# A change to a kernel

A Trainium2 kernel in raw Bass. Each change is traced through the code before it is run; then its result is given, and at the end why.

## The inputs

From the reference program:

~~~python
D_MODEL = 1024
BATCH = 1
SEQ = 256
DEPTH = 2
N_EVEN = (DEPTH + 1) // 2
N_ODD = DEPTH // 2
D_A = D_MODEL // 2
A_CONV = 3
D_B = D_MODEL // 2
POOL_WINDOWS = (2, 4, 8, 16)
POOL_GROUPS = len(POOL_WINDOWS)
POOL_GC = D_B // POOL_GROUPS
EV_IN = 3 * D_A + D_B
EV_MIX = D_A + D_B
D_C = D_MODEL // 2
HEAD_DIM = 64
H_C = D_C // HEAD_DIM
Q_BLOCK = 128
D_D = D_MODEL // 2
D_CONV = 31
OD_IN = 3 * D_C + H_C + 2 * D_D
OD_MIX = D_C + D_D
D_FF = int(math.ceil((8 * D_MODEL / 3) / 256) * 256)
ALPHA = (2.0 * DEPTH) ** 0.25
BETA = (8.0 * DEPTH) ** -0.25
LN_EPS = 1e-5
ATTN_HEADS = 8
ATTN_WIDTH = ATTN_HEADS * HEAD_DIM
GLA_HEADS = 4
GLA_DK = 64
GLA_DV = 128
GLA_K_WIDTH = GLA_HEADS * GLA_DK
GLA_V_WIDTH = GLA_HEADS * GLA_DV
GLA_GATE_RANK = 16
GLA_TAU = 16.0
GLA_CHUNK = 64
MIX_WIDTH = ATTN_WIDTH + GLA_V_WIDTH
IN_WIDTH = 3 * ATTN_WIDTH + 2 * GLA_K_WIDTH + 2 * GLA_V_WIDTH + GLA_GATE_RANK
D_FF_2 = -(-8 * D_MODEL // (3 * 256)) * 256
ROPE_THETA = 500000.0
def setup_inputs(seed=0):
    out = dict(first_inputs(seed))
    for name, value in second_inputs(seed + 1).items():
        if name != "x":
            out[name + "_2"] = value
    return out
def setup_inputs(seed=0):
    import zlib
    import numpy as np
    out = dict(_drawn_inputs(seed))
    spreads = {}
    factors = {'od_cn_b': 3.993}
    for name, (base, spread) in spreads.items():
        noise = np.random.default_rng([zlib.crc32(name.encode()), seed]).standard_normal(out[name].shape)
        drawn = base * np.exp(spread * noise) if base else spread * noise
        out[name] = __import__('jax').numpy.asarray(drawn.astype(out[name].dtype))
    for name, factor in factors.items():
        out[name] = (out[name] * factor).astype(out[name].dtype)
    return out
~~~

## The kernel

This version passes the check below. Parts that the changes do not touch are left out, as marked.

~~~python
from contextlib import ExitStack
import concourse.bass as bass
from concourse import mybir
ALU = mybir.AluOpType
ACT = mybir.ActivationFunctionType
AX_X = mybir.AxisListType.X
F32 = mybir.dt.float32
F32R = mybir.dt.float32r
I32 = mybir.dt.int32
P = 128
D = 1024
SEQ = 256
NT = SEQ // P
KD = D // P
CH = 512
D_FF = 2816
FC = 256
NC = D_FF // FC
KF = D_FF // P
HALF = D // 2
# ... lines 21 to 24 left out
HEADS = 8
# ... lines 26 to 28 left out
TAPS = 31
ROPE_HALF = 8
ROPE_THETA = 500000.0
RANK = 16
GLA_H = 4
# ... lines 34 to 39 left out
PAD = 16
LAYERS = ("even", "odd", "hyb", "hyb")
# ... lines 42 to 44 left out
COLS = (EV_COLS, OD_COLS, HY_COLS, HY_COLS)
OD_F = 1536
HY_LOW = 3072
GATES = 8
TINY = {1: (0, GATES), 2: (GATES, RANK), 3: (GATES + RANK, RANK)}
TINY_W = GATES + 2 * RANK
LEVELS = (128, 64, 32, 16, 8, 4, 2, 1)
C_IDENT = 0
C_ONE = C_IDENT + P
C_CAUSAL = C_ONE + 1
# ... lines 55 to 57 left out
C_LEVEL = C_SIN + NT * ROPE_HALF
C_POOL = C_LEVEL + (len(LEVELS) - 1) * P
N_CONST = C_POOL + len(WINDOWS) * PAD
# ... lines 61 to 67 stand in the diff
def shape_constants():
    import numpy as np
    c = np.zeros((P, N_CONST), np.float32)
# ... lines 71 to 96 left out
        self.sem, self.per, self.layers = sem, per, layers
    def at(self, layer, i):
        return self.layers.index(layer) * self.per + i + 1
class Chain:
    def __init__(self, eng, sem):
        self.eng, self.sem, self.n = eng, sem, 0
    def step(self, ins):
        self.n += 1
        ins.then_inc(self.sem, 1)
        return self.n
    def settle(self, n=None):
        self.eng.wait_ge(self.sem, self.n if n is None else n)
# ... lines 109 to 116 left out
def blocks_kernel(nc, a, out):
    ctx = ExitStack()
    with ctx:
        top = [1280]
        def place(name, shape, dt, at=None):
            size = 4
            for n in shape[1:]:
                size *= n
            if at is None:
                at = top[0]
                top[0] += (size + 31) // 32 * 32
            return nc.alloc_sbuf_tensor_at(name, list(shape), dt, offset=at), at
        raw, _ = place("raw", [P, N_RAW, 2 * CH], F32)
        w_hi, _ = place("w_hi", [P, N_W, 2 * CH], F32R)
        w_lo, _ = place("w_lo", [P, N_W, 2 * CH], F32R)
        x, _ = place("x", [P, NT, D], F32)
        a_hi, at_a = place("a_hi", [P, KD, SEQ], F32R)
        a_lo, _ = place("a_lo", [P, KD, SEQ], F32R)
        h_hi, at_h = place("h_hi", [P, KF, SEQ], F32R)
        h_lo, at_hl = place("h_lo", [P, KF, SEQ], F32R)
        rows, at_rows = place("rows", [P, 3, D], F32)
# ... lines 138 to 146 stand in the diff
        glu, _ = place("glu", [P, 2, NT, FC], F32)
        assert top[0] <= nc.SBUF_PARTITION_SIZE_BYTES, top[0]
        tiny_raw, _ = place("tiny_raw", [P, KD, TINY_W], F32, at_s)
        prow, _ = place("prow", [N_ROWS, HALF], F32, at_s + 4096)
        squares, _ = place("squares", [P, D], F32, at_s)
        Y_LO = KF - KD
        at_m = at_h + KD * SEQ * 4
        def scratch(name, shape, slot):
            return place(name, shape, F32, int(at_m + 4096 * slot))[0]
# ... lines 156 to 158 left out
        qT, _ = place("qT", [P, 4, SEQ], F32, at_hl + Y_LO * SEQ * 4)
        kT, _ = place("kT", [P, 4, SEQ], F32, at_h)
        p_v = scratch("p_v", [P, NT, CH], 2)
        y_tok = scratch("y_tok", [P, NT, CH], 6)
        N_PROBS = 4
        probs = late("probs", [P, N_PROBS, 3 * P], 0)
        probsT = late("probsT", [P, 2, 3 * P], 6144)
        o_bias, _ = place("o_bias", [P, HEADS, 3 * P], F32, at_rows + 4 * D)
        cum_rows = nc.dram_tensor("cum_rows", (GATES, SEQ), F32, kind="Internal").ap()
# ... lines 168 to 177 left out
        e_u, _ = place("e_u", [P, 4, PAD + SEQ], F32, at_h)
        e_sA, _ = place("e_sA", [P, 4, PAD + SEQ], F32, at_hl + Y_LO * SEQ * 4)
        e_edge, _ = place("e_edge", [P, 4, PAD], F32, at_hl + (Y_LO + 5) * SEQ * 4)
        PADT = TAPS - 1
        o_d1 = scratch("o_d1", [P, NT, CH], 3)
        o_d2 = scratch("o_d2", [P, NT, CH], 4)
        o_pad = scratch("o_pad", [P, 4, PADT + SEQ], 3)
        o_acc = scratch("o_acc", [P, 4, SEQ], 5)
# ... lines 186 to 191 stand in the diff
        g_qkT = scratch("g_qkT", [P, 4, SEQ], 3)
        g_v = scratch("g_v", [P, NT, CH], 4)
        g_r = scratch("g_r", [P, NT, CH], 5)
        g_o = scratch("g_o", [P, NT, CH], 0)
# ... lines 196 to 202 stand in the diff
        ident = const[:, C_IDENT:C_IDENT + P]
        bn = stat[:, 0:24].rearrange("p (t h s) -> p t h s", t=NT, h=2)
        mv = stat[:, 24:28].rearrange("p (t s) -> p t s", t=NT)
# ... lines 206 to 220 left out
        ps = ctx.enter_context(nc.psum_tensor("ps", [P, 8, CH], F32))
        acc, tb = ps[:, 0:4, :], ps[:, 4:8, :]
        IN_BANK = ((0, 2), (1, 3))
        FFN_BANK = ((0, 2), (6, 7), (1, 3))
        FFN_BUF = (0, 1, 0)
        NA = [len(c) for c in COLS]
        U_A, U_B, U_C, U_D, u = [], [], [], [], 0
# ... lines 228 to 237 left out
        def out_at(l, c, t):
            return 2 * sum(NA[:l]) + (2 * t + c if c < 2 else 2 * c + t) + 1
# ... lines 240 to 250 left out
        hyb = [2, 3]
        def stage(name, per, layers=None):
            return Stage(sem(name), per, every if layers is None else layers)
        raw_in = [sem(f"raw_in{i}") for i in range(N_RAW)]
        x_in = [[sem(f"x_in{t}_{h}") for h in range(2)] for t in range(NT)]
        const_in, prow_in, params_in, rows_in, out_done = sem("const_in"), sem("prow_in"), sem("params_in"), sem("rows_in"), sem("out_done")
        w_high, w_low, w_used = sem("w_high"), sem("w_low"), sem("w_used")
        acc_done = sem("acc_done")
        a_out = sem("a_out")
# ... lines 260 to 271 left out
        x_ready = stage("x_ready", NT, bounds)
        act_step, dve_step, pool_step = sem("act_step"), sem("dve_step"), sem("pool_step")
        set_up, tiny_high, params_turned, params_out = sem("set_up"), sem("tiny_high"), sem("params_turned"), sem("params_out")
        tiny_done = sem("tiny_done")
# ... lines 276 to 282 stand in the diff
        o_fourth = stage("o_fourth", 1, [1])
        o_conv, o_back, o_spread, o_scaled = stage("o_conv", 1, [1]), stage("o_back", NT, [1]), stage("o_spread", NT, [1]), stage("o_scaled", NT, [1])
        o_normed, o_silu = stage("o_normed", NT, [1]), stage("o_silu", NT, [1])
        roped = stage("roped", 1, hyb)
        qk_turned, q_out, k_out = stage("qk_turned", 4, attn), stage("q_out", 2, attn), stage("k_out", 2, attn)
        logits, lows, weighed = stage("logits", HEADS, attn), stage("lows", HEADS, attn), stage("weighed", HEADS, attn)
        p_turned, attended = stage("p_turned", HEADS, attn), stage("attended", HEADS, attn)
        p_even, p_odd_a, p_odd_v = stage("p_even", HEADS // 2, attn), stage("p_odd_a", HEADS // 2, [1]), stage("p_odd_v", HEADS // 2, hyb)
        shared = stage("shared", NT, attn)
        a_spread, a_scaled, a_normed = (stage(n, NT, hyb) for n in ("a_spread", "a_scaled", "a_normed"))
        y_turned, y_high, y_low = stage("y_turned", 4, attn), stage("y_high", 4, attn), stage("y_low", 4, attn)
        l_sum, l_out, z_done, z_out, z_log = (stage(n, 1, hyb) for n in ("l_sum", "l_out", "z_done", "z_out", "z_log"))
# ... lines 295 to 298 left out
        g_done, g_spread, g_rooted, g_normed = stage("g_done", NT, hyb), stage("g_spread", 1, hyb), stage("g_rooted", 1, hyb), stage("g_normed", NT, hyb)
# ... lines 300 to 303 left out
        def w_ffn(l):
            if l < 2:
                both = a["ffn_w_in"][l].rearrange("(k p) (h c n) -> h p k c n", p=P, h=2, n=FC)
# ... lines 307 to 329 left out
        def heads(ap, n):
            return ap.rearrange("p (h d) -> p h d", h=n)
# ... lines 332 to 354 left out
        def level_rows(h):
            return slice(GLA_DK * (h % 2), GLA_DK * (h % 2 + 1)), h // 2
# ... lines 357 to 407 left out
        def _(pe):
# ... lines 409 to 456 left out
            def out_units(l, units, t, halves=(0, 1)):
                for i in units:
                    k = out_order(l)[i]
                    if t == 1 and i == turn_after(2 * l):
                        turn_x(2 * l + 1, 0)
                    mm = rows_unit(Unit(U_B[l] + i), h_hi[:, k, :], h_lo[:, Y_LO + k, :], i == 0, i == KD - 1, (t,), halves)
                    if t == 1:
                        mm.then_inc(w_used, 1)
                    elif i == KD - 1:
                        mm.then_inc(acc_done, 1)
            def down(l):
# ... lines 468 to 475 left out
                for t in range(NT):
                    for k in range(joint, KF):
# ... lines 478 to 481 left out
                        mm = rows_unit(Unit(U_D[l] + k), h_hi[:, k, :], h_lo[:, k, :], False, k == KF - 1, (t,))
# ... lines 483 to 486 left out
            def turn_x(kk, t):
# ... lines 488 to 491 left out
                src = nbuf[:, :] if kk > 0 and pre[kk - 1] else x[:, t, :]
# ... lines 493 to 499 left out
            def turn_blocks(bank, src, col, st):
# ... lines 501 to 504 left out
                tr.then_inc(st.sem, 1)
            def turn_tile(bank, src, st):
                for b in range(4):
                    tr = nc.tensor.transpose(ps[:, bank, P * b:P * (b + 1)], src[:, P * b:P * (b + 1)], ident)
                tr.then_inc(st.sem, 1)
            def tiny(l, bank, st):
                c0, w = TINY[l]
                pe.wait_ge(tiny_done, 1)
                o = tb[0:w, bank, 0:SEQ]
                for k in range(KD):
                    wh, wl = tiny_hi[:, k, c0:c0 + w], tiny_lo[:, k, c0:c0 + w]
                    nc.tensor.matmul(o, wh, a_hi[:, k, :], start=(k == 0), stop=False)
# ... lines 517 to 522 stand in the diff
                    for b in range(4):
                        tr = nc.tensor.transpose(tb[:, 3, N_ROWS * b:N_ROWS * (b + 1)], prow[:, P * b:P * (b + 1)],
                                                 ident[0:N_ROWS, 0:N_ROWS])
                    tr.then_inc(params_turned, 1)
                if (c, q) == (2, 0):
                    pe.wait_ge(a_out, out_at(0, 1, 1))
# ... lines 529 to 533 left out
                if (c, q) == (3, 0):
                    pe.wait_ge(a_out, out_at(0, 2, 1))
# ... lines 536 to 538 left out
            def even_rest():
# ... lines 540 to 542 left out
                for i in range(2):
                    for g in range(2 * i, 2 * i + 2):
                        mm = nc.tensor.matmul(tb[:, i, SEQ * (g % 2):SEQ * (g % 2 + 1)], w_grp[:, g, :], e_pool[:, g, :],
# ... lines 546 to 559 left out
            def odd_hook(c, q):
# ... lines 561 to 566 left out
                if (c, q) == (3, 2):
                    pe.wait_ge(o_fbiased.sem, o_fbiased.at(1, 0))
                    pe.wait_ge(a_out, out_at(1, 2, 1))
                    turn_qk(1, 0)
                if (c, q) == (4, 1):
                    pe.wait_ge(a_out, out_at(1, 3, 1))
                    pe.wait_ge(q_out.sem, q_out.at(1, 1))
                    turn_qk(1, 1)
            def odd_rest():
# ... lines 576 to 604 stand in the diff
                            mm = nc.tensor.matmul(tb[:, 2, SEQ * b:SEQ * (b + 1)], w_up[:, l - 2, P * b:P * (b + 1)], g_lowT[:, :],
                                                  start=True, stop=True)
                        mm.then_inc(z_done.sem, 1)
                    if (c, q) == (1, 3):
                        pe.wait_ge(a_out, out_at(l, 0, 1))
# ... lines 610 to 621 left out
            def level(l, n):
                if n:
                    pe.wait_ge(g_scaled.sem, g_scaled.at(l, n - 1))
# ... lines 625 to 634 stand in the diff
                            ks, qs, at, w = g_x[r, 1, b, 0:P], g_x[r, 1, b, P:SEQ], far_at(h) % 2, P
                        else:
                            ks, at, w = g_x[r, n % 2, b, tok], kept_at(h, t) % 4, P // 2
                            qs = right(ks, LEVELS[n - 1])
                        mm = nc.tensor.matmul(tb[:, h % 2, w * at:w * (at + 1)], ks, qs, start=True, stop=True)
                mm.then_inc(g_pair.sem, 1)
            def hyb_rest(l):
                attention(l)
                pe.wait_ge(y_low.sem, y_low.at(l, 0))
                out_units(l, range(2), 0, (1,))
                pe.wait_ge(shared.sem, shared.at(l, 0))
# ... lines 646 to 654 left out
            def linear_values(l):
                pe.wait_ge(g_kept.sem, g_kept.at(l, NL))
                pe.wait_ge(a_out, out_at(l, NA[l] - 1, 1))
                for t in range(NT):
                    for h in range(GLA_H):
# ... lines 660 to 662 left out
                        mm = nc.tensor.matmul(acc[:, 1 + 2 * t, cols], g_att[:, kept_at(h, t), :], g_v[:, t, cols],
# ... lines 664 to 668 left out
            def pair_logits(l, j):
                if j:
                    pe.wait_ge(lows.sem, lows.at(l, 2 * j - 1))
                for i in range(2):
                    r = slice(HD * i, HD * (i + 1))
                    nc.tensor.matmul(tb[:, i, 0:P], qT[r, j, 0:P], kT[r, j, 0:P], start=True, stop=True)
                for i in range(2):
                    r = slice(HD * i, HD * (i + 1))
                    nc.tensor.matmul(tb[:, i, P:3 * P], qT[r, j, P:SEQ], kT[r, j, :], start=True,
                                     stop=True).then_inc(logits.sem, 1)
            def head_turn(l, h):
                pe.wait_ge(weighed.sem, weighed.at(l, h))
                if h >= 2:
                    pe.wait_ge(p_out(l, h).sem, p_out(l, h).at(l, h // 2 - 1))
                for i in range(3):
                    tr = nc.tensor.transpose(tb[:, 2 + h % 2, P * i:P * (i + 1)], probs[:, h % N_PROBS, P * i:P * (i + 1)], ident)
                tr.then_inc(p_turned.sem, 1)
            def head_values(l, h):
                pe.wait_ge(p_out(l, h).sem, p_out(l, h).at(l, h // 2))
                cols = slice(HD * h, HD * (h + 1))
                pT = probsT[:, h % 2, :]
                nc.tensor.matmul(acc[:, 0, cols], pT[:, 0:P], p_v[:, 0, cols], start=True, stop=True)
                nc.tensor.matmul(acc[:, 2, cols], pT[:, P:2 * P], p_v[:, 0, cols], start=True, stop=False)
                nc.tensor.matmul(acc[:, 2, cols], pT[:, 2 * P:3 * P], p_v[:, 1, cols], start=False,
                                 stop=True).then_inc(attended.sem, 1)
            def fourth_block(taps):
                for k in taps:
                    pe.wait_ge(o_diagonal.sem, o_diagonal.at(1, k))
                    nc.tensor.matmul(acc[:, 3, 0:SEQ], o_diag[:, k % N_DIAG, :], o_pad[:, 3, k:k + SEQ], start=(k == 0),
                                     stop=(k == TAPS - 1)).then_inc(o_tapped.sem, 1)
            def attention(l):
                pe.wait_ge(q_out.sem, q_out.at(l, 1))
# ... lines 701 to 725 stand in the diff
                    pe.wait_ge(ready.sem, ready.at(l, t))
                    turn_tile(y_part(l, first + t)[2], src[:, t, :], y_turned)
            def turn_ffn(l, c, buf):
                pe.wait_ge(glu_done, glu_at(l, c, 1))
                if not isinstance(c, int) or c > 0:
# ... lines 731 to 767 left out
        def _(act):
# ... lines 769 to 775 left out
            def feed(n):
                for u in range(fed[0], min(n, U_END)):
                    high(Unit(u))
                fed[0] = max(fed[0], min(n, U_END))
# ... lines 780 to 794 left out
                def settle(before):
                    if pre[k]:
                        act.wait_ge(spread2.sem, spread2.at(k, before))
                    elif not is_ln[k]:
                        act.wait_ge(squared.sem, squared.at(k, before))
# ... lines 800 to 824 left out
            def chunk_out(l, c, t):
                tile_done(act, t, l, "A", c)
                bank, f = acc[:, IN_BANK[c % 2][t], :], ACT.Copy
# ... lines 828 to 838 left out
            def even_step(c):
                if c == 1:
# ... lines 841 to 844 left out
                    for i in range(2):
                        nc.scalar.activation(e_cT[:, 2 * i:2 * i + 2, :], blocks(i), ACT.Copy).then_inc(e_act.sem, 1)
                if c == 2:
                    for i in range(2):
                        act.wait_ge(e_turned.sem, e_turned.at(0, 4 + i))
                        nc.scalar.activation(e_u[:, 2 * i:2 * i + 2, PAD:], blocks(i), ACT.Copy).then_inc(e_act.sem, 1)
            def even_rest():
                for g in range(4):
                    act.wait_ge(e_turned.sem, e_turned.at(0, 6 + g // 2))
                    nc.scalar.activation(h_hi[:, 4 + g, :], tb[:, g // 2, SEQ * (g % 2):SEQ * (g % 2 + 1)], ACT.Copy,
                                         scale=pcol[:, g, R_PSCALE:R_PSCALE + 1]).then_inc(e_high.sem, 1)
                for i in range(2):
                    act.wait_ge(e_dve.sem, e_dve.at(0, 2 + i))
# ... lines 858 to 864 stand in the diff
                    nc.scalar.activation(o_f[:, 0, :], tb[0:GATES, 2, 0:SEQ], ACT.Identity,
                                         bias=fbias[:, 0:1]).then_inc(o_fbiased.sem, 1)
                    log_sigmoid_part(o_f[:, 0], o_f[:, 1], o_f[:, 2], o_f[:, 3], o_fbiased, o_soft, 1)
                    act.wait_ge(o_turned.sem, o_turned.at(1, 1))
                    for i in range(2):
                        nc.scalar.activation(o_pad[:, 2 * i:2 * i + 2, PADT:], blocks(i), ACT.Copy).then_inc(o_padded.sem, 1)
                if c == 2:
                    act.wait_ge(o_fcum.sem, o_fcum.at(1, 0))
                    act.dma_start(cum_rows, o_f[:, 1, :]).then_inc(cum_kept, 16)
                if c == 3:
                    q_part(1)
# ... lines 876 to 882 stand in the diff
                    k_part(1)
            def log_sigmoid_part(z, z_abs, e, soft, ready, done, l):
                act.wait_ge(ready.sem, ready.at(l, 0))
                chain.step(nc.scalar.activation(z_abs, z, ACT.Abs))
# ... lines 887 to 890 left out
            def odd_rest():
                attention(1)
                for slot, col, row in norm_rows(2)[1:]:
                    act.dma_start(rows[:, slot, col:col + row.shape[0]], row.partition_broadcast(P)).then_inc(rows_in, 16)
                act.wait_ge(o_tapped.sem, o_tapped.at(1, TAPS - 1))
# ... lines 896 to 898 left out
                for t in range(NT):
                    act.wait_ge(y_turned.sem, y_turned.at(1, 2 + t))
                    for b in range(4):
                        ins = nc.scalar.activation(o_y[:, t, b, :], tb[:, t, P * b:P * (b + 1)], ACT.Silu,
                                                   scale=pcol[:, b, R_CNG:R_CNG + 1], bias=pcol[:, b, R_CNB:R_CNB + 1])
                        if b < 3:
                            chain.step(ins)
                    ins.then_inc(o_silu.sem, 1)
# ... lines 907 to 916 stand in the diff
                        col = 2 * (l - 2) + b
                        ins = nc.scalar.activation(g_z[:, b, :], tb[:, 2, SEQ * b:SEQ * (b + 1)], ACT.Identity,
# ... lines 919 to 949 left out
            def linear_squares(l):
                for t in range(NT):
                    act.wait_ge(g_done.sem, g_done.at(l, t))
                    for h in range(GLA_H):
                        ins = nc.scalar.activation(nbuf[:, CH * t + P * h:CH * t + P * (h + 1)],
                                                   acc[:, 1 + 2 * t, GLA_DV * h:GLA_DV * (h + 1)], ACT.Square,
                                                   accum_out=g_ssq[:, t, h:h + 1])
                ins.then_inc(g_spread.sem, 1)
# ... lines 958 to 961 left out
            def diagonals(taps):
                for k in taps:
                    if k >= N_DIAG:
                        act.wait_ge(o_tapped.sem, o_tapped.at(1, k - N_DIAG))
                    nc.scalar.activation(o_diag[:, k % N_DIAG, :], ident, ACT.Copy,
                                         scale=pcol[:, 3, R_DW + k:R_DW + k + 1]).then_inc(o_diagonal.sem, 1)
            def k_part(l):
                for i in range(2):
                    act.wait_ge(qk_turned.sem, qk_turned.at(l, 2 + i))
                    nc.scalar.activation(kT[:, 2 * i:2 * i + 2, :], blocks(2 + i), ACT.Copy).then_inc(k_out.sem, 1)
            def turned_weights(l, h):
                act.wait_ge(p_turned.sem, p_turned.at(l, h))
                if h >= 2:
                    act.wait_ge(attended.sem, attended.at(l, h - 2))
                nc.scalar.activation(probsT[:, h % 2, :], tb[:, 2 + h % 2, 0:3 * P], ACT.Copy).then_inc(p_out(l, h).sem, 1)
            def weights(l, h):
                at = h % N_PROBS
                act.wait_ge(lows.sem, lows.at(l, h))
                for t, part in enumerate((slice(0, P), slice(P, 3 * P))):
                    ins = nc.scalar.activation(probs[:, at, part], probs[:, at, part], ACT.Exp, scale=-1.0,
# ... lines 982 to 999 stand in the diff
                    act.wait_ge(y_turned.sem, y_turned.at(l, i))
                    nc.scalar.activation(h_hi[:, b:b + 4, P * t:P * (t + 1)],
                                         ps[:, bank, :].rearrange("p (b n) -> p b n", b=4), ACT.Copy).then_inc(y_high.sem, 1)
# ... lines 1003 to 1007 left out
            def ffn_split(l, c):
                act.wait_ge(h_turned.sem, c + h_turned.at(l, 0))
                dst = h_hi[:, :, :].rearrange("p (c b) n -> p c b n", b=2)[:, c, :, :]
                nc.scalar.activation(dst, blocks(0), ACT.Copy).then_inc(h_high.sem, 1)
            params = [(prow[row:row + src.shape[0], :], src, prow_in) for row, src in (
                (R_EVCONV, a["ev_conv_w"][0]), (R_PSCALE, a["ev_pool_scale"]), (R_DW, a["od_dw_w"][0]), (R_DWB, a["od_dw_b"]),
                (R_CNG, a["od_cn_g"]), (R_CNB, a["od_cn_b"]), (R_GLAB, a["gla_b_gate_2"].rearrange("(o l) n -> o (l n)", o=1)))]
            params.append((const[:, P:N_CONST], a["shape_consts"][:, P:N_CONST], const_in))
            params.append((w_grp[:, :, :], a["ev_pool_w"][0].rearrange("g c d -> c g d"), params_in))
            for l, col in ((1, OD_F), (2, HY_LOW), (3, HY_LOW)):
# ... lines 1018 to 1024 stand in the diff
                del params[:n]
            x_split(0, 0, (0,))
# ... lines 1027 to 1088 left out
        def _(dve):
# ... lines 1090 to 1095 left out
            def feed(n):
                for u in range(fed[0], min(n, U_END)):
                    low(Unit(u))
                fed[0] = max(fed[0], min(n, U_END))
# ... lines 1100 to 1105 left out
            def boundary(k, t, units=0):
# ... lines 1107 to 1110 left out
                if is_ln[k]:
                    for h in range(2):
                        xh = x[:, t, CH * h:CH * (h + 1)]
                        ins = V.scalar_tensor_tensor(xh, xh, ALPHA, acc[:, 2 * t + h, :], ALU.mult, ALU.add)
# ... lines 1115 to 1129 left out
                    ins = V.scalar_tensor_tensor(xt, xt, rstd[:, t:t + 1], rows[:, 1, :], ALU.mult, ALU.add)
                else:
# ... lines 1132 to 1145 left out
                    ins = V.scalar_tensor_tensor(xt, nbuf[:, :], rstd[:, t:t + 1], xt, ALU.mult, ALU.add)
# ... lines 1147 to 1170 left out
            def even_step(c):
# ... lines 1172 to 1186 left out
                if c == 2:
# ... lines 1188 to 1208 left out
                    V.tensor_tensor(e_pool[:, :, 0:PAD], e_edge[:, :, :], e_u[:, :, PAD:2 * PAD], ALU.subtract).then_inc(e_pooled.sem, 1)
            def even_rest():
                for g in range(4):
                    dve.wait_ge(e_high.sem, e_high.at(0, 1 + 2 * (g // 2)))
                    V.scalar_tensor_tensor(h_lo[:, Y_LO + 4 + g, :], tb[:, g // 2, SEQ * (g % 2):SEQ * (g % 2 + 1)],
                                           pcol[:, g, R_PSCALE:R_PSCALE + 1], h_hi[:, 4 + g, :].bitcast(F32),
                                           ALU.mult, ALU.subtract).then_inc(e_low.sem, 1)
# ... lines 1216 to 1219 left out
                for i in range(2):
                    dve.wait_ge(e_high.sem, e_high.at(0, 4 + i))
                    V.tensor_tensor(h_lo[:, Y_LO + 2 * i:Y_LO + 2 * i + 2, :], e_y[:, 2 * i:2 * i + 2, :],
# ... lines 1223 to 1229 stand in the diff
                for _ in range(min(n, len(taps))):
                    k, b = taps.pop(0)
                    w, src = pcol[:, b, R_DW + k:R_DW + k + 1], o_pad[:, b, k:k + SEQ]
                    if k == 0:
                        ins = V.tensor_scalar(o_acc[:, b, :], src, w, pcol[:, b, R_DWB:R_DWB + 1], ALU.mult, ALU.add)
                    else:
                        chain.settle(tap_step[b])
                        ins = V.scalar_tensor_tensor(o_acc[:, b, :], src, w, o_acc[:, b, :], ALU.mult, ALU.add)
                    if taps:
                        tap_step[b] = chain.step(ins)
                    else:
                        ins.then_inc(o_conv.sem, 1)
            def odd_step(c, end):
                if c == 1:
# ... lines 1244 to 1250 left out
                    V.tensor_tensor_scan(o_f[:, 1, :], ones, o_f[:, 0, :], 0.0, ALU.mult, ALU.add).then_inc(o_fcum.sem, 1)
# ... lines 1252 to 1255 left out
                    for _ in range(4):
                        convolve(3)
                        feed(fed[0] + 1)
                if c == 2:
                    convolve(8)
# ... lines 1261 to 1282 stand in the diff
                    V.tensor_scalar(o_z[:, t, :], tb[:, 2 + t, :], c_mv[:, t, 0:1], c_rstd[:, t:t + 1], ALU.subtract,
                                    ALU.mult).then_inc(o_normed.sem, 1)
                for t in range(NT):
                    dve.wait_ge(y_high.sem, y_high.at(1, 2 + t))
                    tok = slice(P * t, P * (t + 1))
                    V.tensor_tensor(h_lo[:, Y_LO + 4:Y_LO + 8, tok], o_y[:, t, :, :], h_hi[:, 4:8, tok].bitcast(F32),
                                    ALU.subtract).then_inc(y_low.sem, 1)
                feed(U_C[1] + 4)
            def rope(l):
                dve.wait_ge(a_out, out_at(l, 2, 1))
# ... lines 1293 to 1346 left out
            def keep(l, n):
                dve.wait_ge(g_pair.sem, g_pair.at(l, n))
                for par in range(2):
                    pair = tb[:, par, :]
                    if n == 0:
                        ins = V.tensor_tensor(g_att[:, 4 * par:4 * par + 4, :], pair.rearrange("p (i n) -> p i n", i=4),
# ... lines 1353 to 1355 left out
                    else:
# ... lines 1357 to 1359 left out
                        src = pair[:, 0:2 * P].rearrange("p (i j m) -> p i j m", i=4, m=m)
# ... lines 1361 to 1364 left out
            def linear_norm(l, t):
                dve.wait_ge(g_rooted.sem, g_rooted.at(l, 0))
                chain.step(V.tensor_tensor(heads(g_o[:, t, :], GLA_H), heads(acc[:, 1 + 2 * t, :], GLA_H),
                                           g_rstd[:, t, :].unsqueeze(2).broadcast_to([P, GLA_H, GLA_DV]), ALU.mult))
# ... lines 1369 to 1381 stand in the diff
                for t in range(NT):
                    dve.wait_ge(a_scaled.sem, a_scaled.at(l, t))
                    V.scalar_tensor_tensor(y_tok[:, t, :], y_tok[:, t, :], a_rstd[:, t:t + 1], rows[:, 2, 0:HALF], ALU.mult,
# ... lines 1385 to 1391 left out
            def head_lows(l, h):
                at = h % N_PROBS
                dve.wait_ge(logits.sem, logits.at(l, h))
                if h >= N_PROBS:
                    dve.wait_ge(p_turned.sem, p_turned.at(l, h - N_PROBS))
                for t, part in enumerate((slice(0, P), slice(P, 3 * P))):
                    bias = o_bias[:, h, part] if LAYERS[l] == "odd" else const[:, C_DIL + part.start:C_DIL + part.stop]
                    ins = V.tensor_tensor_reduce(probs[:, at, part], tb[:, h % 2, part], bias, 1.0, -3.0 * MASKED, ALU.add, ALU.min,
                                                 low_of[:, at, t:t + 1])
                    if t == 0:
                        chain.step(ins)
# ... lines 1403 to 1424 stand in the diff
                chain.settle()
                dve.wait_ge(attended.sem, attended.at(l, HEADS - 1))
                for t in range(NT):
                    V.tensor_tensor(heads(y_tok[:, t, :], HEADS), heads(acc[:, 2 * t, :], HEADS),
                                    share_of[:, t, :].unsqueeze(2).broadcast_to([P, HEADS, HD]), ALU.mult).then_inc(shared.sem, 1)
            def split_y(l, which):
                for i in which:
                    b, t, bank = y_part(l, i)
                    tok = slice(P * t, P * (t + 1))
                    dve.wait_ge(y_high.sem, y_high.at(l, i))
                    V.tensor_tensor(h_lo[:, Y_LO + b:Y_LO + b + 4, tok], ps[:, bank, :].rearrange("p (b n) -> p b n", b=4),
                                    h_hi[:, b:b + 4, tok].bitcast(F32), ALU.subtract).then_inc(y_low.sem, 1)
# ... lines 1437 to 1493 left out
        def _(pool):
# ... lines 1495 to 1501 left out
            def boundary(k):
                for t in range(NT):
# ... lines 1504 to 1512 left out
                    if pre[k]:
                        pool.wait_ge(spread2.sem, spread2.at(k, t))
# ... lines 1515 to 1525 stand in the diff
                if LAYERS[l] == "hyb":
                    pool.wait_ge(g_spread.sem, g_spread.at(l, 0))
# ... lines 1528 to 1553 left out
~~~

## The check

Each version is built for the chip and then run in the instruction-level simulator with its race detector on. The run must end, and the outputs must be finite and agree with the reference within bounds. A version can fail by a data race, a semaphore race, a deadlock, NaN or inf, wrong values, a read of memory that it has not written, or a refusal by the build. The simulator fills memory that was never written with NaN and refuses most reads of bytes that still belong to an earlier tile. The race detector takes semaphore waits and drains, with what follows from them, as order. Queue order serves between TensorE's matmuls and transposes, except in the row-tile case below; on another engine it does not order a compute instruction's write after an earlier compute instruction's read, whatever the distance. It also counts as data races, when nothing orders them, two engines on one PSUM bank and 32-partition quadrant, reads included; two matmuls from different row tiles of one tiling mode into one bank and quadrant; and two Pool instructions in which different Q7 cores both read or both write the same 16 partitions, the cores being counted from each operand's start partition. A wait on an engine's compute instruction covers its earlier compute instructions. Most reads of SBUF or PSUM bytes last written under another tensor's name are refused, padding included.

## Change 1, to the kernel above

~~~diff
--- before.py
+++ after.py
@@ -61,7 +61,7 @@
 R_EVCONV, R_PSCALE, R_DW, R_DWB, R_CNG, R_CNB, R_GLAB = 0, 3, 4, 35, 36, 37, 38
 N_ROWS = 39
 PROW = 16 * 7
-PARAMS = 16 * 6
+PARAMS = 16 * 7
 N_RAW = 4
 N_W = 12
 LOOP = 3
@@ -138,9 +138,10 @@
         nbuf, _ = place("nbuf", [P, D], F32)
         const, _ = place("const", [P, N_CONST], F32)
         pcol, _ = place("pcol", [P, 4, N_ROWS], F32)
-        w_up, _ = place("w_up", [RANK, 2, SEQ], F32)
-        tiny_hi, _ = place("tiny_hi", [P, KD, TINY_W], F32R)
-        tiny_lo, _ = place("tiny_lo", [P, KD, TINY_W], F32R)
+        w_up, _ = place("w_up", [2 * RANK, 2, SEQ], F32)
+        tiny_hi, _ = place("tiny_hi", [P, KD, GATES], F32R)
+        tiny_lo, _ = place("tiny_lo", [P, KD, GATES], F32R)
+        low_w, _ = place("low_w", [P, KD, 2, 2, RANK], F32R)
         fbias, _ = place("fbias", [GATES, 1], F32)
         stat, _ = place("stat", [P, 160], F32)
         silu, at_s = place("silu", [P, 2, NT, FC], F32)
@@ -186,6 +187,7 @@
         o_z = late("o_z", [P, NT, CH], 6144)
         o_y = late("o_y", [P, NT, 4, P], 10240)
         N_DIAG = 8
+        PAIR_TAPS = 6
         o_diag = scratch("o_diag", [P, N_DIAG, P], 6)
         o_f, _ = place("o_f", [GATES, 4, SEQ], F32, at_s)
         g_pqk = scratch("g_pqk", [P, NT, CH], 3)
@@ -196,7 +198,7 @@
         g_z, _ = place("g_z", [P, 2, SEQ], F32, at_s)
         g_e, _ = place("g_e", [P, 2, SEQ], F32, at_s + 2048)
         g_b, _ = place("g_b", [P, 2, SEQ], F32, at_s + 4096)
-        g_lowT, _ = place("g_lowT", [RANK, SEQ], F32, at_s + 6400)
+        g_lowT, _ = place("g_lowT", [2 * RANK, SEQ], F32, at_s + 6400)
         g_x = scratch("g_x", [P, 2, 2, SEQ], 6)
         g_att, _ = place("g_att", [P, 2 * GLA_H, P], F32, at_h + 4 * SEQ * 4)
         g_far, _ = place("g_far", [P, GLA_H, P], F32, at_hl + (Y_LO + 4) * SEQ * 4)
@@ -276,7 +278,7 @@
         e_turned, e_act, e_dve = stage("e_turned", 10, [0]), stage("e_act", 4, [0]), stage("e_dve", 4, [0])
         e_pooled, e_high, e_low = stage("e_pooled", 1, [0]), stage("e_high", 6, [0]), stage("e_low", 6, [0])
         o_gated, o_turned, o_padded = stage("o_gated", 1, [1]), stage("o_turned", 2, [1]), stage("o_padded", 2, [1])
-        o_fsum, o_fbiased, o_fcum, o_masked = (stage(n, 1, [1]) for n in ("o_fsum", "o_fbiased", "o_fcum", "o_masked"))
+        o_fsum, o_fbiased, o_fcum = (stage(n, 1, [1]) for n in ("o_fsum", "o_fbiased", "o_fcum"))
         o_soft = stage("o_soft", 1, [1])
         cum_kept, cum_spread = sem("cum_kept"), sem("cum_spread")
         o_diagonal, o_tapped = stage("o_diagonal", TAPS, [1]), stage("o_tapped", TAPS, [1])
@@ -517,6 +519,14 @@
                     nc.tensor.matmul(o, wl, a_hi[:, k, :], start=False, stop=False)
                     mm = nc.tensor.matmul(o, wh, a_lo[:, k, :], start=False, stop=(k == KD - 1))
                 mm.then_inc(st.sem, 1)
+            def low_rank(l, bank, st):
+                pe.wait_ge(tiny_done, 1)
+                o = tb[0:2 * RANK, bank, 0:SEQ]
+                for k in range(KD):
+                    both = low_w[:, k, l - 2, :, :].rearrange("p s r -> p (s r)")
+                    nc.tensor.matmul(o, both, a_hi[:, k, :], start=(k == 0), stop=False)
+                    mm = nc.tensor.matmul(o, both, a_lo[:, k, :], start=False, stop=(k == KD - 1))
+                mm.then_inc(st.sem, 1)
             def even_hook(c, q):
                 if (c, q) == (1, 3):
                     pe.wait_ge(prow_in, PROW)
@@ -576,29 +586,31 @@
                 for i in range(2):
                     pe.wait_ge(o_padded.sem, o_padded.at(1, i))
                 attention(1)
+                turn_y(1, shared, 0)
+                pe.wait_ge(y_low.sem, y_low.at(1, 0))
+                out_units(1, range(2), 0)
                 pe.wait_ge(o_conv.sem, o_conv.at(1, 0))
                 pe.wait_ge(o_fourth.sem, o_fourth.at(1, 0))
                 for t in range(NT):
                     for b in range(4):
                         tr = nc.tensor.transpose(tb[:, 2 + t, P * b:P * (b + 1)], o_acc[:, b, P * t:P * (t + 1)], ident)
                     tr.then_inc(o_back.sem, 1)
-                turn_y(1, shared, 0)
-                pe.wait_ge(y_low.sem, y_low.at(1, 0))
-                out_units(1, range(4), 0)
+                out_units(1, range(2, 4), 0)
                 pe.wait_ge(y_low.sem, y_low.at(1, 1))
+                pe.wait_ge(shared.sem, shared.at(1, 1))
+                out_units(1, range(3), 1)
                 for t in range(NT):
                     pe.wait_ge(o_normed.sem, o_normed.at(1, t))
                     turn_tile(y_part(1, 2 + t)[2], o_z[:, t, :], y_turned)
-                pe.wait_ge(shared.sem, shared.at(1, 1))
-                out_units(1, range(2), 1)
+                out_units(1, range(3, 4), 1)
                 pe.wait_ge(y_low.sem, y_low.at(1, 2))
                 out_units(1, range(4, KD), 0)
                 pe.wait_ge(y_low.sem, y_low.at(1, 3))
-                out_units(1, range(2, KD), 1)
+                out_units(1, range(4, KD), 1)
             def hyb_hook(l):
                 def hook(c, q):
                     if (c, q) == (0, 2):
-                        tiny(l, 0, l_sum)
+                        low_rank(l, 0, l_sum)
                     if (c, q) == (1, 1):
                         pe.wait_ge(l_out.sem, l_out.at(l, 0))
                         for b in range(2):
@@ -625,10 +637,10 @@
                     pe.wait_ge(g_kept.sem, g_kept.at(l, n - 1))
                 else:
                     pe.wait_ge(gqk_out.sem, gqk_out.at(l, 1))
-                for h in range(GLA_H):
-                    r, b = level_rows(h)
-                    for t in range(1 if n == 1 else NT):
-                        tok = slice(P * t, P * (t + 1))
+                for b in range(2):
+                    for t, half in [(t, half) for t in range(1 if n == 1 else NT) for half in range(2)]:
+                        h = 2 * b + half
+                        r, tok = level_rows(h)[0], slice(P * t, P * (t + 1))
                         if n == 0:
                             ks, qs, at, w = g_qkT[r, 2 + b, tok], g_qkT[r, b, tok], kept_at(h, t) % 4, P
                         elif n == 1:
@@ -701,25 +713,31 @@
                 pe.wait_ge(k_out.sem, k_out.at(l, 1))
                 if LAYERS[l] == "hyb":
                     pe.wait_ge(g_kept.sem, g_kept.at(l, NL))
+                odd = LAYERS[l] == "odd"
                 pair_logits(l, 0)
-                if LAYERS[l] == "hyb":
+                if odd:
+                    pe.wait_ge(a_out, out_at(l, NA[l] - 1, 1))
+                    fourth_block(range(PAIR_TAPS))
+                else:
                     linear_values(l)
-                else:
-                    pe.wait_ge(a_out, out_at(l, NA[l] - 1, 1))
+                pair_logits(l, 1)
+                head_turn(l, 0)
+                head_turn(l, 1)
                 for j in range(HEADS // 2):
-                    if j + 1 < HEADS // 2:
-                        pair_logits(l, j + 1)
-                    head_turn(l, 2 * j)
-                    head_turn(l, 2 * j + 1)
-                    if LAYERS[l] == "odd":
-                        fourth_block(range(8 * j, min(8 * j + 8, TAPS)))
-                    if j:
-                        head_values(l, 2 * j - 2)
-                        head_values(l, 2 * j - 1)
-                    if LAYERS[l] == "hyb" and j == 2:
+                    last = j == HEADS // 2 - 1
+                    if odd:
+                        fourth_block(range(PAIR_TAPS * (j + 1), PAIR_TAPS * (j + 1) + (3 if last else PAIR_TAPS)))
+                    head_values(l, 2 * j)
+                    if j + 2 < HEADS // 2:
+                        pair_logits(l, j + 2)
+                    head_values(l, 2 * j + 1)
+                    if not odd and j == 2:
                         turn_y(l, g_normed, 0)
-                head_values(l, HEADS - 2)
-                head_values(l, HEADS - 1)
+                    if not last:
+                        head_turn(l, 2 * j + 2)
+                        head_turn(l, 2 * j + 3)
+                if odd:
+                    fourth_block(range(PAIR_TAPS * (HEADS // 2) + 3, TAPS))
             def turn_y(l, ready, first):
                 src = g_o if ready is g_normed else y_tok
                 for t in range(NT):
@@ -858,7 +876,9 @@
                     nc.scalar.activation(h_hi[:, 2 * i:2 * i + 2, :], e_y[:, 2 * i:2 * i + 2, :], ACT.Copy).then_inc(e_high.sem, 1)
                 feed(U_C[0])
                 act.wait_ge(params_in, PARAMS)
-                nc.scalar.activation(tiny_hi[:, :, :], tiny_raw[:, :, :], ACT.Copy).then_inc(tiny_high, 1)
+                nc.scalar.activation(tiny_hi[:, :, :], tiny_raw[:, :, 0:GATES], ACT.Copy)
+                nc.scalar.activation(low_w[:, :, :, 0, :], tiny_raw[:, :, GATES:].rearrange("p k (l r) -> p k l r", l=2),
+                                     ACT.Copy).then_inc(tiny_high, 1)
             def odd_step(c, end):
                 if c == 1:
                     act.wait_ge(o_fsum.sem, o_fsum.at(1, 0))
@@ -876,7 +896,6 @@
                 feed(end)
                 if c == 2:
                     act.wait_ge(cum_kept, 16)
-                    act.dma_start(o_bias[:, :, 0:P], cum_rows[:, 0:P].partition_broadcast(P)).then_inc(cum_spread, 16)
                     act.dma_start(o_bias[:, :, P:3 * P], cum_rows.partition_broadcast(P)).then_inc(cum_spread, 16)
                     diagonals(range(N_DIAG))
                 if c == 3:
@@ -907,10 +926,11 @@
                     chain.settle()
                     act.wait_ge(o_silu.sem, o_silu.at(1, t))
                     nc.scalar.activation(h_hi[:, 4:8, P * t:P * (t + 1)], o_y[:, t, :, :], ACT.Copy).then_inc(y_high.sem, 1)
+                feed(U_C[1] + 4)
             def hyb_step(l, c, end):
                 if c == 0:
                     act.wait_ge(l_sum.sem, l_sum.at(l, 0))
-                    nc.scalar.activation(g_lowT[:, :], tb[0:RANK, 0, 0:SEQ], ACT.Copy).then_inc(l_out.sem, 1)
+                    nc.scalar.activation(g_lowT[:, :], tb[0:2 * RANK, 0, 0:SEQ], ACT.Copy).then_inc(l_out.sem, 1)
                     feed(end)
                     act.wait_ge(z_done.sem, z_done.at(l, 0))
                     for b in range(2):
@@ -982,18 +1002,21 @@
                                                bias=low_of[:, at, t:t + 1], accum_out=total[:, t, h:h + 1])
                 ins.then_inc(weighed.sem, 1)
             def attention(l):
+                odd = LAYERS[l] == "odd"
                 for j in range(HEADS // 2):
                     weights(l, 2 * j)
                     weights(l, 2 * j + 1)
+                    if odd:
+                        diagonals(range(PAIR_TAPS * j + N_DIAG, min(PAIR_TAPS * (j + 1) + N_DIAG, TAPS)))
+                    elif j == 0:
+                        linear_squares(l)
+                    elif j == HEADS // 2 - 1:
+                        split_y(l, (0,))
                     turned_weights(l, 2 * j)
-                    if LAYERS[l] == "odd":
+                    if odd:
                         turned_weights(l, 2 * j + 1)
-                        diagonals(range(8 * j + 8, min(8 * j + 16, TAPS)))
-                        feed(fed[0] + 1)
-                    if LAYERS[l] == "hyb" and j == 0:
-                        linear_squares(l)
-                    if LAYERS[l] == "hyb" and j == 2:
-                        split_y(l, (0, 1))
+                if not odd:
+                    split_y(l, (1,))
             def split_y(l, which):
                 for i in which:
                     b, t, bank = y_part(l, i)
@@ -1018,7 +1041,8 @@
                 c0, w = TINY[l]
                 params.append((tiny_raw[:, :, c0:c0 + w], w_in(l)[:, col:col + w].rearrange("(k p) n -> p k n", p=P), params_in))
             params.append((fbias[:, :], a["od_forget_b"].rearrange("o g -> g o"), params_in))
-            params.append((w_up[:, :, :], a["gla_w_gate_up_2"].rearrange("l k n -> k l n"), params_in))
+            for part in range(2):
+                params.append((w_up[RANK * part:RANK * (part + 1), :, :], a["gla_w_gate_up_2"].rearrange("l k n -> k l n"), params_in))
             def load_params(n):
                 for dst, src, landed in params[:n]:
                     act.dma_start(dst, src).then_inc(landed, 16)
@@ -1223,7 +1247,9 @@
                                     h_hi[:, 2 * i:2 * i + 2, :].bitcast(F32), ALU.subtract).then_inc(e_low.sem, 1)
                 feed(U_C[0])
                 dve.wait_ge(tiny_high, 1)
-                V.tensor_tensor(tiny_lo[:, :, :], tiny_raw[:, :, :], tiny_hi[:, :, :].bitcast(F32), ALU.subtract).then_inc(tiny_done, 1)
+                V.tensor_tensor(low_w[:, :, :, 1, :], tiny_raw[:, :, GATES:].rearrange("p k (l r) -> p k l r", l=2),
+                                low_w[:, :, :, 0, :].bitcast(F32), ALU.subtract)
+                V.tensor_tensor(tiny_lo[:, :, :], tiny_raw[:, :, 0:GATES], tiny_hi[:, :, :].bitcast(F32), ALU.subtract).then_inc(tiny_done, 1)
             taps = [(k, b) for k in range(TAPS) for b in range(3)]
             tap_step = {}
             def convolve(n):
@@ -1261,22 +1287,27 @@
                     feed(end)
                     convolve(8)
                 if c == 3:
-                    convolve(8)
                     feed(end)
-                    convolve(6)
+                    convolve(7)
                 if c == 4:
-                    convolve(6)
                     feed(end)
+                    dve.wait_ge(const_in, 16 * 2)
+                    dve.wait_ge(cum_spread, 16)
+                    causal = const[:, C_CAUSAL:C_CAUSAL + P].unsqueeze(1).broadcast_to([P, HEADS, P])
+                    chain.step(V.tensor_tensor(o_bias[:, :, 0:P], o_bias[:, :, P:2 * P], causal, ALU.add))
+                    chain.step(V.tensor_tensor(o_bias[:, :, 2 * P:3 * P], o_bias[:, :, 2 * P:3 * P], causal, ALU.add))
+                    chain.settle()
             def odd_rest():
-                attention(1, lambda h: convolve(8))
+                attention(1, lambda j: convolve(12))
+                share(1)
+                convolve(4)
+                split_y(1, (0, 1))
                 convolve(len(taps))
-                share(1)
                 for t in range(NT):
                     dve.wait_ge(o_back.sem, o_back.at(1, t))
                     chain.step(V.bn_stats(c_bn[:, t, :], tb[:, 2 + t, :]))
                     chain.settle()
                     V.bn_aggr(c_mv[:, t, :], c_bn[:, t, :]).then_inc(o_spread.sem, 1)
-                    split_y(1, (t,))
                 for t in range(NT):
                     dve.wait_ge(o_scaled.sem, o_scaled.at(1, t))
                     dve.wait_ge(o_spread.sem, o_spread.at(1, t))
@@ -1369,13 +1400,11 @@
                 chain.settle()
                 V.tensor_tensor(g_o[:, t, :], g_o[:, t, :], g_r[:, t, :], ALU.mult).then_inc(g_normed.sem, 1)
             def hyb_rest(l):
-                def beside(h):
-                    if h == 0:
+                def beside(j):
+                    if j == 0:
                         output_gate(l, 1)
-                    elif h in (2, 3):
-                        linear_norm(l, h - 2)
-                    elif h in (5, 6):
-                        split_y(l, (h - 5,))
+                    else:
+                        linear_norm(l, j - 2) if j > 1 else None
                 output_gate(l, 0)
                 attention(l, beside)
                 share(l)
@@ -1403,22 +1432,21 @@
                 ins.then_inc(lows.sem, 1)
             def attention(l, beside):
                 tile_done(dve, 1, l, "A", NA[l] - 1)
-                if LAYERS[l] == "odd":
-                    dve.wait_ge(o_masked.sem, o_masked.at(l, 0))
-                head_lows(l, 0)
-                head_lows(l, 1)
                 for j in range(HEADS // 2):
-                    beside(2 * j)
-                    if j + 1 < HEADS // 2:
-                        head_lows(l, 2 * j + 2)
-                        head_lows(l, 2 * j + 3)
-                    if LAYERS[l] == "hyb":
-                        h = 2 * j + 1
-                        dve.wait_ge(p_turned.sem, p_turned.at(l, h))
-                        if h >= 2:
-                            dve.wait_ge(attended.sem, attended.at(l, h - 2))
-                        V.tensor_copy(probsT[:, h % 2, :], tb[:, 2 + h % 2, 0:3 * P]).then_inc(p_odd_v.sem, 1)
-                    beside(2 * j + 1)
+                    head_lows(l, 2 * j)
+                    head_lows(l, 2 * j + 1)
+                    if LAYERS[l] == "hyb" and j:
+                        turned_weights(l, 2 * j - 1)
+                    beside(j)
+                if LAYERS[l] == "hyb":
+                    split_y(l, (0,))
+                    turned_weights(l, HEADS - 1)
+                    split_y(l, (1,))
+            def turned_weights(l, h):
+                dve.wait_ge(p_turned.sem, p_turned.at(l, h))
+                if h >= 2:
+                    dve.wait_ge(attended.sem, attended.at(l, h - 2))
+                V.tensor_copy(probsT[:, h % 2, :], tb[:, 2 + h % 2, 0:3 * P]).then_inc(p_odd_v.sem, 1)
             def share(l):
                 dve.wait_ge(weighed.sem, weighed.at(l, HEADS - 1))
                 chain.step(V.reciprocal(share_of[:, :, :], total[:, :, :]))
@@ -1515,11 +1543,6 @@
                         root(rstd2[:, one], ssq2[:, one], 1.0 / D, RMS_EPS, scaled2, 1)
             for l in every:
                 if LAYERS[l] == "odd":
-                    pool.wait_ge(const_in, 16 * 2)
-                    pool.wait_ge(cum_spread, 16 * 2)
-                    causal = const[:, C_CAUSAL:C_CAUSAL + P].unsqueeze(1).broadcast_to([P, HEADS, P])
-                    chain.step(nc.gpsimd.tensor_tensor(o_bias[:, :, 0:P], o_bias[:, :, 0:P], causal, ALU.add))
-                    nc.gpsimd.tensor_tensor(o_bias[:, :, 2 * P:3 * P], o_bias[:, :, 2 * P:3 * P], causal, ALU.add).then_inc(o_masked.sem, 1)
                     for t in range(NT):
                         pool.wait_ge(o_spread.sem, o_spread.at(l, t))
                         root(c_rstd[:, t:t + 1], c_mv[:, t, 1:2], 1.0, LN_EPS, o_scaled, 1)
~~~

### Trace

1. Hunks in diff order.
- PARAMS becomes 112.
- w_up gets 32 rows. tiny_hi/tiny_lo shrink to 8 columns, and low_w `[P, KD, 2, 2, RANK]` is new.
- PAIR_TAPS = 6. g_lowT gets 32 rows.
- o_masked is removed.
- `low_rank` writes tb[0:32, 0].
- PE odd_rest is reordered (banks 0-3, 4-7).
- `level` loops b, t, half.
- PE `attention` is reordered: logits, turns, values, taps into acc bank 3 reading o_diag.
- ACT: low_w's high half, one o_bias DMA, a feed at the end of odd_rest, g_lowT copy, attention order, w_up loaded twice.
- DVE: low_w's low half, convolve counts, o_bias masking, odd_rest, `beside`, attention, `turned_weights`.
- Pool: masking removed.

2. Parameters. params_in targets are w_grp, three tiny_raw parts, fbias and two w_up parts. That is 7 DMAs, 7 × 16 = 112 = PARAMS. The calls to `load_params` are left out, so whether the 15th entry gets issued cannot be read. Space: the old pair took 2 × 8 × 40 × 4 = 2560 bytes; the new one takes 2 × 256 + 2048 = 2560. w_up keeps its bytes per partition.

3. Low rank. Is low_w fully written before PE reads it? ACT writes part 0 from `tiny_raw[:, :, GATES:]` (32 columns, l × r = 2 × 16) and increments tiny_high. DVE waits for it, writes part 1, then tiny_lo with tiny_done. PE waits for `tiny_done`, and a wait covers the engine's earlier instructions. The operands have three free dims (8, 2, 16), within the three-dimensional patterns of `tensor_tensor`. Rows 0-15 of the product hold hi·a and rows 16-31 hold lo·a. w_up repeats its rows, so K = 32 sums both. g_lowT ends at at_s + 7424, inside silu plus glu (8192 bytes). This closes.

4. `level`. The reorder gives h0t0, h1t0, h0t1, h1t1, then b = 1. `tb[:, h % 2]` keeps row half 0 in bank 4 and row half 1 in bank 5, so two row tiles never share a bank. Every matmul has start and stop, so clearing a bank's bits loses nothing. The Trainium skill's TensorE page says matmuls complete in program order, so the increment on the last one holds.

5. o_bias masking on DVE. One DMA writes columns 128:384, and DVE waits for `cum_spread` 16 = 1 × 16. Its first operation reads 128:256, written under the name o_bias, and writes 0:128. The second works in place on 256:384. Does it overwrite live rows/nbuf bytes? The old 0:128 DMA was issued by ACT at the same point as the surviving one, whose completion DVE awaits, so the same earlier accesses are ordered. `chain.settle()` precedes the reads in head_lows. The only printed waiter on o_masked goes with it.

6. Attention, hybrid layers, for a cycle.
- PE: logits 0, linear_values, logits 1 (lows of head 1), turns 0 and 1. Then j = 0: values 0, logits 2 (lows of head 3), values 1, turns 2 and 3.
- DVE: lows 0, 1, gate; lows 2, 3, turned 1; lows 4, 5 (pair 2 logits, p_turned 0 and 1), turned 3, linear_norm 0; lows 6, 7, turned 5, linear_norm 1.
- PE j = 2: values 4 and 5 (turned 5 precedes linear_norm 1), turn_y on g_normed, turns 6 and 7.
- ACT j = 3: weights 6 and 7, split_y 0 (already turned), turned 6, then split_y 1. DVE: split_y 0, turned 7, split_y 1.

Each wait points to an earlier item; no cycle.

7. Attention, odd layer, taps against diagonals (N_DIAG = 8).
- PE taps: 0..5; j = 0: 6..11; j = 1: 12..17; j = 2: 18..23; j = 3: 24..26; tail 27..30. That covers all 31.
- ACT diagonals: 0..7 beforehand; then 8..13 (taps 0..5), 14..19 (taps 6..11), 20..25 (taps 12..17), 26..30 (taps 18..22).

The ring itself is safe and no wait is circular. The tail is new in one respect: it is issued after head_values(7).

8. What guards o_diag's bytes against later owners? `o_diag = scratch("o_diag", [P, N_DIAG, P], 6)` and `y_tok = scratch("y_tok", [P, NT, CH], 6)`. Both start at at_m + 4096·6. o_diag has 8 × 128 × 4 = 4096 bytes and y_tok has 2 × 512 × 4 = 4096, so they coincide. y_tok[:, 0] covers ring slots 0-3 and y_tok[:, 1] covers slots 4-7. Tail taps 27, 28, 29, 30 read slots 3, 4, 5, 6.

9. Who writes y_tok in layer 1? DVE `share(1)`: it waits for `weighed.at(l, HEADS - 1)`, settles its own chain, waits for `attended.at(l, HEADS - 1)`, then writes y_tok for t = 0 and 1. attended for head 7 is incremented by the last matmul of head_values(1, 7). In the new PE order, `fourth_block(range(PAIR_TAPS * (HEADS // 2) + 3, TAPS))` = 27..30 is issued after that matmul. attended 7 therefore says nothing about those four reads.

10. Could another wait cover them? Before share, DVE runs head_lows (waits on logits and p_turned) and convolve(12), whose printed body waits only on DVE's own chain. All logits and p_turned increments also precede the tail on PE. weighed comes from ACT weights(7), before the tail's last o_tapped. ACT waits for `o_tapped.at(1, TAPS - 1)` later, in its odd_rest, and DVE needs nothing from that before share. The wait on y_high comes only after the y_tok writes. So DVE writes y_tok while PE may read o_diag, unordered. Before the change, taps 24..30 came ahead of head_values(6) and (7), and attended 7 covered them.

11. Remaining places.
- Convolve counts: the visible 16 + 7 + 48 + 4 plus layer-1 step 1's 12 leave 6 of 93 to the last call, and o_conv is incremented once.
- PE odd_rest: out_units for t = 0 use banks 0 and 1 after shared. For t = 1, banks 2 and 3 follow o_fourth and shared 1. Transposes into banks 6 and 7 follow o_fourth.
- `turn_after` is left out, so whether turn_x(3, 0) now falls at unit 2 or 3 of t = 1, ahead of the end of t = 0, is undecided.
- ACT's removed feeds: `feed(U_C[1] + 4)`, new at the end of its odd_rest, likely takes their place.

12. Weighing. The unordered pair is PE's read of o_diag slots 3-6 for taps 27..30 against DVE's write of y_tok over the same SBUF bytes in layer 1. It holds on every schedule, since no semaphore path joins them. The unseen `load_params` and `turn_after` are only possible faults. The forecast is that the race detector reports the data race in layer 1, at share(1).

Verdict before the run: it fails with a data race (chance of passing: 4 in 100).

### Result

The version failed with a data race.

~~~text
RaceCondition: Single-core race (core 0)
WRITE(y_tok_76) without proper synchronization with prior op READ(o_diag_99) which is PE instruction #1592, but this WRITE is only synchronized with PE instructions through #1591.
Prior Instruction I-3064 :  PE Matmult wait:S[o_diagonal]>=28 out=[dt.float32@ps_set+1536:[[4096, 128], [1, 256]]] in=[dt.float32@o_pad_95_set+885:[[1144, 128], [1, 256]], dt.float32@o_diag_99_set+384:[[1024, 128], [1, 128]]] start_tensor_calc=False stop_tensor_calc=False tile_size=(128, 128) tile_position=(0, 0)  update:S[o_tapped]++1
Current Instruction I-9553 : DVE TensorTensor wait:S[attended]>=8 out=[dt.float32@y_tok_76_set:[[1024, 128], [1, 512]]] in=[dt.float32@ps_set:[[4096, 128], [1, 512]], dt.float32@stat_66_set+68:[[160, 128], [1, 8], [0, 64]]] op=AluOpType.mult  update:S[shared]++1
~~~

## Trying a fix

Steps 8 to 10 found it: `share(1)`'s y_tok write waits only for attended>=8 (PE #1591), while #1592 is tap 27's o_diag read. The repair can order all four tail taps before that write; waiting for the last `o_tapped` in `share` keeps the new PE order.

~~~diff
--- before.py
+++ after.py
@@ -1453,4 +1453,6 @@
                 chain.settle()
                 dve.wait_ge(attended.sem, attended.at(l, HEADS - 1))
+                if LAYERS[l] == "odd":
+                    dve.wait_ge(o_tapped.sem, o_tapped.at(l, TAPS - 1))
                 for t in range(NT):
                     V.tensor_tensor(heads(y_tok[:, t, :], HEADS), heads(acc[:, 2 * t, :], HEADS),
~~~

The wait reaches 31 only after tap 30, so both y_tok writes follow every o_diag read and, through `o_diagonal`, ACT's writes. The tail taps need only ACT's diagonals 26 to 30, which need `lows` that DVE has already produced, so no cycle arises. No space or count changes. The remaining risk is a fault behind the first one, mainly in the unprinted `turn_after`, `load_params` and ACT lines; a pass is more likely. Chance of passing: 82 in 100.

The patched version passed the check.

The run confirms that the added wait clears the report with the new PE order kept; the patched version was not run on a chip. It cures the fault, but the t = 0 write, which needs tap 27, now also waits for taps 28 to 30: neither y_tok write can start before the tail has ended. "Need only ACT's diagonals 26 to 30" is not exact: the tail's own waits are for diagonals 27 to 30, and PE issues the tail after `head_values(1, 7)`; neither needs `share(1)`, so there is still no cycle. "Waits only for attended>=8" is false: `share` also has `dve.wait_ge(weighed.sem, weighed.at(l, HEADS - 1))`. No other printed place needs mending.

## Why change 1 failed

The deciding rule comes from the check: a wait on an engine's compute instruction covers that instruction and the engine's earlier compute instructions, never the later ones. The trace shows what protected these lines before the change: every tap was issued before `head_values` 6 and 7, so the wait on `attended` covered them.

The Trainium skill's architecture page calls unsynchronised concurrent access to the same memory a real hazard, so a chip could take overwritten weights; whether the timing would do so is not run.

The trace in hindsight. The verdict before the run was right. Steps 8 to 10 decided it, and they hold.

Steps 2 and 11 left doubts on unprinted lines: `load_params` issuing the 15th entry, and `turn_after` placing `turn_x`. Step 11's word on the removed ACT feeds was an inference. The patched version keeps all of these lines and passes, which settles them for the check. The trace named no second certain fault, and the run showed none.

To carry over. When reads are moved behind the instruction whose semaphore released a buffer, list every tensor placed on the same bytes and check that the next writer's wait still covers the last moved read.
